# A change to a kernel

A Trainium2 kernel in raw Bass. Each change is traced through the code before it is run; then its result is given, and at the end why.

## The inputs

From the reference program:

~~~python
D_MODEL = 1024
BATCH = 1
SEQ = 256
DEPTH = 2
N_MIXERS = 2
N_HEADS = 4
QK_DIM = D_MODEL // (2 * N_HEADS)
V_DIM = D_MODEL // N_HEADS
CHUNK = 128
GATE_CAP = 15.0
CONV_WIDTH = 3
D_FF = 4 * D_MODEL
EPS = 1e-6
N_MLSTM_LAYERS = (DEPTH + 1) // 2
N_CONV_LAYERS = DEPTH // 2
QK_COLS = N_HEADS * QK_DIM
MLSTM_IN = 2 * QK_COLS + 2 * D_MODEL + 2 * N_HEADS
CONV_IN = 3 * D_MODEL
DEPTH_2 = 1
N_MEM = 256
D_MIX = D_MODEL
RET_WIDTH = D_MIX // 2
RET_HEADS = 4
RET_HEAD_DIM = RET_WIDTH // RET_HEADS
POOL_WIDTH = D_MIX - RET_WIDTH
POOL_WINDOWS = (2, 4, 8, 16)
POOL_GROUP = POOL_WIDTH // len(POOL_WINDOWS)
IN_COLS = 4 * RET_WIDTH + POOL_WIDTH
ROPE_BASE = 10000.0
XA_HEADS = 4
XA_HEAD_DIM = D_MODEL // XA_HEADS
D_FF_2 = ((8 * D_MODEL // 3 + 255) // 256) * 256
_drawn_inputs = setup_inputs
def setup_inputs(seed=0):
    out = dict(first_inputs(seed))
    for name, value in second_inputs(seed + 1).items():
        if name != "x":
            out[name + "_2"] = value
    return out
def setup_inputs(seed=0):
    import zlib
    import numpy as np
    out = dict(_drawn_inputs(seed))
    spreads = {}
    factors = {'mix_norm_g_2': 8.0,
     'ret_gn_g_2': 8.0,
     'pool_scale_2': 3.168,
     'xa_norm_g_2': 8.0,
     'mem_norm_g_2': 8.0,
     'ffn_norm_g_2': 8.0,
     'ffn_conv_b_2': 39.329}
    for name, (base, spread) in spreads.items():
        noise = np.random.default_rng([zlib.crc32(name.encode()), seed]).standard_normal(out[name].shape)
        drawn = base * np.exp(spread * noise) if base else spread * noise
        out[name] = __import__('jax').numpy.asarray(drawn.astype(out[name].dtype))
    for name, factor in factors.items():
        out[name] = (out[name] * factor).astype(out[name].dtype)
    return out
~~~

## The kernel

This version passes the check below. Parts that the changes do not touch are left out, as marked.

~~~python
import math
from contextlib import ExitStack
import numpy as np
import concourse.bass as bass
from concourse import mybir
P = 128
T = 256
TT = T // P
D = 1024
C = D // P
F1 = 4 * D
F2 = ((8 * D // 3 + 255) // 256) * 256
# ... lines 13 to 17 left out
XH = D // NH
# ... lines 19 to 26 left out
HL = 2
PHASES = [
    ("qk", 4, 4, "V"), ("v", 4, 4, "A"), ("o", 4, 4, "V"),
    ("out0", 4, 4, "A"), ("f4", 1, 1, "A"), ("f0", 1, 1, "V"), ("up0", 16, 16, "V"), ("down0", 16, 4, "A"), ("f1", 1, 1, "V"),
    ("cin", 12, 12, "AVV"), ("out1", 4, 4, "A"), ("f5", 1, 1, "A"), ("f2", 1, 1, "V"),
    ("up1", 16, 16, "V"), ("down1", 16, 4, "A"), ("f6", 1, 1, "A"), ("f3", 1, 1, "V"),
    ("rq", 4, 4, "V"), ("ru", 2, 2, "V"), ("rv", 2, 2, "A"), ("rg", 2, 2, "V"), ("out2", 4, 4, "V"),
    ("wq", 4, 4, "V"), ("f7", 1, 1, "A"), ("wo", 4, 4, "V"),
    ("fup", 2 * F2 // 256, 2 * F2 // 256, "V"), ("fdown", F2 // P // 2, 4, "V"),
]
SLAB0, GROUP0, DRAIN = {}, {}, []
_s = _g = 0
_count = {"A": 0, "V": 0}
for _name, _ns, _ng, _eng in PHASES:
    SLAB0[_name], GROUP0[_name] = _s, _g
    for _i in range(_ng):
        _e = _eng[_i % len(_eng)]
        _count[_e] += 1
        DRAIN.append((_e, _count[_e]))
    _s, _g = _s + _ns, _g + _ng
SLABS = _s
PCOL, _c = {}, 0
for _name, _n in [("g00", C), ("g01", C), ("g02", C), ("g03", C), ("g10", C), ("g11", C), ("g12", C), ("g13", C),
                  ("ghn", C), ("wconv", 3 * C), ("gmix", C), ("gret", NH), ("pscale", NH), ("gxa", C), ("gmem", C),
                  ("gffn", C), ("fw", 3 * 2 * F2 // P), ("fb", 2 * F2 // P), ("gfin", C), ("bgates", 2 * NH)]:
# ... lines 52 to 55 left out
FC = F2 // P
NORMS = ["pre", "pre", "post", "pre", "post", "pre", "post", "pre", "post", "pre", "pre", "pre", "last"]
def build(nc, xT, memT, pos, weights, wgate, params, poolw, tri, mask, select, decay, freq, recount, out):
# ... lines 59 to 61 left out
    with ctx:
# ... lines 63 to 72 left out
        def sem(name):
            return ctx.enter_context(nc.semaphore(name))
        raw = [sb(f"raw{i}", [P, SLAB], f32) for i in range(RAW)]
        wH = [sb(f"wH{i}", [P, SLAB], f32r) for i in range(HL)]
        wL = [sb(f"wL{i}", [P, SLAB], f32r) for i in range(HL)]
# ... lines 78 to 82 left out
        rtok = sb("rtok", [P, TT], f32)
# ... lines 84 to 90 left out
        ident = sb("ident", [P, P], f32)
        ones = sb("ones", [P, P], f32)
        Rs = sb("Rs", [P, T], f32)
# ... lines 94 to 99 left out
        sq = [squares[:, i, :, :] for i in range(4)]
# ... lines 101 to 118 left out
        hH = sb("hH", [P, F1 // P, T], f32r, at)
        hL = sb("hL", [P, F1 // P, T], f32r, at)
# ... lines 121 to 210 left out
        pn = ctx.enter_context(nc.psum_tensor("pn", [P, 512], f32))
        pa = ctx.enter_context(nc.psum_tensor("pa", [P, 512], f32))
        pb = ctx.enter_context(nc.psum_tensor("pb", [P, 512], f32))
        pc = ctx.enter_context(nc.psum_tensor("pc", [P, 512], f32))
        bank_of = (pb, pc, pn, pa)
        s_raw = [sem(f"raw_loaded{i}") for i in range(RAW)]
        s_hi, s_lo = sem("weights_hi"), sem("weights_lo")
        s_slab = sem("slab_done")
        s_half = sem("first_half_done")
        s_first = sem("first_half_loaded")
        s_group = sem("glu_group_done")
        s_drain = {"A": sem("drained_act"), "V": sem("drained_dve")}
        s_par, s_cst, s_mem = sem("params_loaded"), sem("ident_and_wgates_loaded"), sem("memory_loaded")
        s_x = [sem(f"x_loaded{i}") for i in range(4)]
        s_set, s_causal = sem("constants_set"), sem("masks_loaded")
        s_xnH, s_xn = sem("xn_hi"), sem("xn_ready")
        s_mmH, s_mm = sem("memory_hi"), sem("memory_ready")
        s_sq, s_sqa = sem("squares"), sem("squares_added")
        s_sum, s_ms, s_r, s_R = sem("sumsq"), sem("mean_sq"), sem("r_ready"), sem("R_done")
        s_Rs = sem("R_kept")
        s_t, s_xadd, s_xaddV = sem("y_scaled"), sem("x_added_pool"), sem("x_added_dve")
        s_dch, s_ach, s_pch = sem("dve_chain"), sem("act_chain"), sem("pool_chain")
        s_mixH, s_mix = sem("mix_hi"), sem("mix_ready")
        s_hs, s_hidH, s_hid = sem("hidden_squared"), sem("hidden_hi"), sem("hidden_ready")
        s_wgs, s_gates, s_gz, s_gt, s_gcap, s_sp = [sem("gates_" + n) for n in (
            "weights_gained", "multiplied", "biased", "tanh", "capped", "softplus")]
        s_cum, s_av, s_avT, s_mrow, s_mT, s_md, s_em = [sem("m_" + n) for n in (
            "log_sums", "a", "a_turned", "row_maxima", "maxima_turned", "minus_m", "exp_minus_m")]
        s_osig = sem("output_gate_sigmoid")
        s_S, s_darg, s_dexp, s_P, s_num, s_numk = [sem("head_" + n) for n in (
            "scores", "exponents", "decays", "probabilities", "numerator", "numerator_kept")]
        s_hms, s_hr, s_hn, s_hT, s_mixf = [sem("head_" + n) for n in ("mean_sq", "r", "normed", "turned", "gated")]
        s_u, s_cv, s_cf = [sem("conv_" + n) for n in ("input", "last_tap", "output")]
        s_pos, s_rc = sem("positions_loaded"), sem("retention_consts_loaded")
        s_trig, s_trigd = sem("angles_ready"), sem("sine_cosine")
        s_rot, s_ropc, s_rops, s_rqk = [sem("rotary_" + n) for n in ("halves_swapped", "cosine_part", "sine_part", "done")]
        s_rS, s_rs, s_rO, s_ro = [sem("ret_" + n) for n in ("scores", "decayed", "output", "output_kept")]
        s_rsum, s_rms, s_rr, s_rR, s_rscaled, s_rsg, s_ry = [sem("ret_" + n) for n in (
            "sumsq", "mean_sq", "r", "R", "scaled", "gate_silu", "gated")]
        s_pool, s_pw, s_pf = [sem("pool_" + n) for n in ("means", "multiplied", "scaled")]
        s_xs, s_xneg, s_xe, s_xpn, s_xT, s_xpT, s_xo = [sem("xa_" + n) for n in (
# ... lines 252 to 257 stand in the diff
            return par[:, PCOL[name] + i:PCOL[name] + i + n]
        def over_pair(ap):
            return ap.rearrange("p (a t) -> p a t", a=1).to_broadcast([P, 2, T])
        def slot(g):
            return po[g % 2]
        def kept_before(norm):
            pre = sum(k == "pre" for k in NORMS[:norm])
            return pre, norm - pre
        def squares_added(norm):
            pre, other = kept_before(norm)
            return 5 * pre + 3 * other
        def group_done(p):
            ends = [(2 * FC * (q + 1) - 1) % 16 for q in range(p + 1)]
            s = SLAB0["fdown"] + (2 * FC * (p + 1) - 1) // 16
            if ends[p] == 15:
                return s_slab, s + 1
            if ends[p] == 7:
                return s_half, s + 1
            return s_group, sum(e % 8 != 7 for e in ends)
        block = ctx.enter_context(nc.Block())
        @block.sync
        def _(sp):
            sp.dma_start(x[:, 0:2, :], xT[:, 0:2, :]).then_inc(s_x[0], 16)
            sp.dma_start(par[:, :], params).then_inc(s_par, 16)
# ... lines 282 to 287 left out
            for dst, src in [(ident[:, :], tri[1, :, :]), (wg[:, :, :], wgate)]:
# ... lines 289 to 303 left out
            sp.wait_ge(s_slab, SLAB0["f6"])
            for dst, src in [(decayt[:, :, :], decay), (poolwt[:, :, :], poolw), (recountt[:, :, :], recount)]:
                sp.dma_start(dst, src).then_inc(s_rc, 16)
            with sp.Fori(stop, SLABS // RAW) as i:
                for j in range(RAW):
                    load(i * RAW + j, j)
            for s in range(SLABS // RAW * RAW, SLABS):
                load(s, s % RAW)
            for p in range(4):
                if p < 3:
                    sp.wait_ge(s_outv, p + 1)
# ... lines 315 to 319 left out
        def _(pe):
            def weights_ready(s, half):
                pe.wait_ge(s_lo, s * 2 + half + 1)
            def slot_free(g):
                if g >= 2:
                    e, n = DRAIN[g - 2]
                    pe.wait_ge(s_drain[e], n)
            def products(psum, n, w, k, aH, aL, ac, start, stop):
                wc = slice(k * 256 + n * P, k * 256 + (n + 1) * P)
                pe.matmul(psum[:, n, 0:T], wH[w][:, wc], aH[:, ac, :], start=start, stop=False)
                pe.matmul(psum[:, n, 0:T], wH[w][:, wc], aL[:, ac, :], start=False, stop=False)
                return pe.matmul(psum[:, n, 0:T], wL[w][:, wc], aH[:, ac, :], start=False, stop=stop)
            def slab(s, w, psum, aH, aL, c0=0, first=True, last=True, ready=None, between={}):
                for k in range(8):
                    if k % 4 == 0:
                        weights_ready(s, k // 4)
                    if ready and k % 2 == 0:
                        pe.wait_ge(ready[0], ready[1] + k // 2 + 1)
                    for n in range(2):
                        mm = products(psum, n, w, k, aH, aL, c0 + k, first and k == 0, last and k == 7)
                    if k == 3:
                        mm.then_inc(s_half, 1)
                    if k in between:
                        between[k]()
                mm.then_inc(s_slab, 1)
            def slab_by_token(s, w, psum, aH, aL, between={}):
                for k in range(8):
                    if k % 4 == 0:
                        weights_ready(s, k // 4)
                    wc = slice(k * 256, k * 256 + 256)
                    for t in range(TT):
# ... lines 351 to 353 left out
                        mm = pe.matmul(psum[:, t, 0:256], aH[:, k, tc], wL[w][:, wc], start=False, stop=k == 7)
                    if k == 3:
                        mm.then_inc(s_half, 1)
                    if k in between:
                        between[k]()
                mm.then_inc(s_slab, 1)
            def phase_slab(name, i, aH, aL, by_token=False, ready=None, between={}):
                s, g = SLAB0[name] + i, GROUP0[name] + i
                slot_free(g)
                if by_token:
                    slab_by_token(s, s % HL, slot(g), aH, aL, between)
                else:
                    slab(s, s % HL, slot(g), aH, aL, ready=ready, between=between)
# ... lines 367 to 370 left out
            def norm_sums(n):
                if n:
                    pre, other = kept_before(n)
                    if NORMS[n - 1] == "pre":
                        pe.wait_ge(s_Rs, pre)
# ... lines 376 to 380 left out
                pe.wait_ge(s_sq, 4 * n + 4)
                for t in range(TT):
                    tc = slice(t * P, t * P + P)
                    squared = [sq[0][:, 0, tc]]
                    if NORMS[n] != "pre":
                        squared += [sq[3][:, 0, tc], sq[3][:, 1, tc]]
                    for k, chunk in enumerate(squared):
                        mm = pe.matmul(pn[:, t:t + 1], chunk, ones[:, 0:1], start=k == 0, stop=k == len(squared) - 1)
                mm.then_inc(s_sum, 1)
            def norm_spread(n):
# ... lines 391 to 393 left out
                r = rmem if n == 1 else rtok
                for t in range(TT):
                    mm = pe.matmul(pn[:, 128 + t * P:128 + (t + 1) * P], r[:, t:t + 1].to_broadcast([P, P]), ident[:, :],
                                   start=True, stop=True)
                mm.then_inc(s_R, 1)
            def norm(n):
                return {2: lambda: norm_sums(n), 5: lambda: norm_spread(n)}
            def scores(h):
                bank, row = (pc, pn) if h % 2 else (pa, pb)
# ... lines 403 to 410 left out
            def numerator(h):
                pe.wait_ge(s_P, NH)
                pe.wait_ge(s_drain["A"], h + 1)
# ... lines 414 to 421 left out
            def turn_head(h):
                pe.wait_ge(s_hn, h + 1)
                if h == 0:
                    pe.wait_ge(s_Rs, 2)
                else:
                    pe.wait_ge(s_mixf, h)
                for e in range(2):
                    for t in range(TT):
                        mm = pe.transpose(pn[:, e * T + t * P:e * T + t * P + P],
                                          hn[h % 2][:, t, e * P:(e + 1) * P], ident[:, :])
                mm.then_inc(s_hT, 1)
            def gates(t, chunks):
                pe.wait_ge(s_wgs, 1)
                for k in chunks:
                    mm = pe.matmul(pa[:, t * 8:t * 8 + 8], x[:, k, t * P:(t + 1) * P], wgs[:, k, :], start=k == 0, stop=k == C - 1)
                if t == TT - 1 and k == C - 1:
                    mm.then_inc(s_gates, 1)
            def log_sums():
# ... lines 440 to 442 left out
                pe.matmul(pa[:, 0:NH], trit[:, :], softp[:, 0, :], start=True, stop=True)
                pe.matmul(pa[:, NH:2 * NH], trit[:, :], softp[:, 1, :], start=True, stop=False)
                pe.matmul(pa[:, NH:2 * NH], ones[:, :], softp[:, 0, :], start=False, stop=True).then_inc(s_cum, 1)
            def turn_a():
                pe.wait_ge(s_av, 1)
                for t in range(TT):
                    mm = pe.transpose(pb[0:NH, t * P:(t + 1) * P], av[:, t, :], ident[:, :])
                mm.then_inc(s_avT, 1)
            def turn_maxima():
                pe.wait_ge(s_mrow, 1)
                pe.wait_ge(s_Rs, 1)
                for t in range(TT):
                    mm = pe.transpose(pn[:, t * NH:(t + 1) * NH], mrow[0][:, P + t * P:P + (t + 1) * P], ident[0:NH, 0:NH])
                mm.then_inc(s_mT, 1)
            def first_scores():
                pe.wait_ge(s_drain["V"], 4)
# ... lines 459 to 461 left out
            for _ in range(14):
                pe.matmul(pn[:, 0:P], ones[:, :], ones[:, :], start=True, stop=True)
# ... lines 464 to 485 left out
            def mlp(layer, feed, n_norm, names):
                up, down = f"up{layer}", f"down{layer}"
                s0, g0 = SLAB0[up], GROUP0[up]
                d0 = DRAIN[g0][1]
# ... lines 490 to 492 left out
                with pe.Fori(0, 3) as i:
                    for j in range(4):
                        pe.wait_ge(s_drain["V"], i * 4 + (d0 + 4 + j - 2))
                        slab(i * 4 + (s0 + 4 + j), (s0 + j) % HL, slot(g0 + j), xnH, xnL)
                s0, g0 = SLAB0[down], GROUP0[down]
                d0 = DRAIN[g0][1]
                with pe.Fori(0, 2) as i:
                    for j in range(2):
                        slot_free(g0 + j)
                        pe.wait_ge(s_drain["A"], i * 2 + (d0 + j - 2))
                        for kk in range(4):
                            b = s0 + 4 * j + kk
                            slab(i * 8 + b, b % HL, slot(g0 + j), hH, hL, c0=8 * kk, first=kk == 0, last=kk == 3,
# ... lines 506 to 513 left out
            def ret_scores(h):
# ... lines 515 to 517 left out
                bank = pc if h % 2 else pa
                pe.matmul(bank[:, 0:T], rk[:, h, 0:P], rq[:, h, :], start=True, stop=True)
                pe.matmul(bank[:, T:T + P], rk[:, h, P:T], rq[:, h, P:T], start=True, stop=True).then_inc(s_rS, 1)
            def ret_values(h):
                pe.wait_ge(s_rs, h + 1)
                pe.wait_ge(s_drain["A"], DRAIN[GROUP0["rv"] + 1][1])
                if h == 1:
                    pe.wait_ge(s_rs, NH)
                if h == 2:
                    pe.wait_ge(s_Rs, kept_before(10)[0])
# ... lines 528 to 533 left out
            def pool_product(j):
# ... lines 535 to 540 left out
                for e in range(2):
                    mm = pe.matmul((pb if j else pa)[:, e * T:(e + 1) * T], poolwt[:, 2 * j + e, :], pooled[:, e, :], start=True, stop=True)
                mm.then_inc(s_pw, 1)
            def head_squares():
                pe.wait_ge(s_ro, NH)
                for h in range(NH):
                    for t in range(TT):
                        mm = pe.matmul(pn[:, h * TT + t:h * TT + t + 1], rosq[:, h, t * P:(t + 1) * P], ones[:, 0:1],
                                       start=True, stop=True)
                mm.then_inc(s_rsum, 1)
            def head_spread(h):
                pe.wait_ge(s_rr, 1)
                bank, c = pc if h >= 2 else pa, h % 2 * T
                for t in range(TT):
                    mm = pe.matmul(bank[:, c + t * P:c + (t + 1) * P], rr8[:, h, t:t + 1].to_broadcast([P, P]), ident[:, :],
                                   start=True, stop=True)
                mm.then_inc(s_rR, 1)
# ... lines 558 to 569 left out
            def xa_scores(h):
                pe.wait_ge(s_drain["V"], DRAIN[GROUP0["wq"] + h][1])
                bank = pn if h % 2 else pa
                if h == 0:
                    pe.wait_ge(s_drain["V"], DRAIN[GROUP0["f3"]][1])
                elif h == 1:
                    pe.wait_ge(s_Rs, kept_before(10)[0] + 1)
                else:
                    pe.wait_ge(s_xe, h - 1)
                for t in range(TT):
                    for c in range(2):
                        mm = pe.matmul(bank[:, t * T:(t + 1) * T], xq[h % 2][:, c, t * P:(t + 1) * P], memk[:, 2 * h + c, :],
                                       start=c == 0, stop=c == 1)
                mm.then_inc(s_xs, 1)
            def xa_turn(h):
# ... lines 585 to 587 left out
                for m in range(TT):
                    for t in range(TT):
                        mm = pe.transpose(pb[:, m * T + t * P:m * T + (t + 1) * P], xpn[h % 2][:, t, m * P:(m + 1) * P],
                                          ident[:, :])
                mm.then_inc(s_xT, 1)
            def xa_values(h):
                pe.wait_ge(s_xpT, h + 1)
                pe.wait_ge(s_drain["A"], DRAIN[GROUP0["f7" if h == 3 else "f6"]][1])
                if h:
                    pe.wait_ge(s_mix, 12 + h)
                for c in range(2):
                    for m in range(TT):
                        mm = pe.matmul(pc[:, c * T:(c + 1) * T], memv[:, m, h * XH + c * P:h * XH + (c + 1) * P],
                                       xpT[h % 2][:, m, :], start=m == 0, stop=m == 1)
                mm.then_inc(s_xo, 1)
            phase_slab("wq", 0, xnH, xnL, ready=(s_xn, 20))
            phase_slab("wq", 1, xnH, xnL, between=norm(10))
            phase_slab("wq", 2, xnH, xnL, between={0: lambda: xa_scores(0), 2: lambda: xa_scores(1)})
            phase_slab("wq", 3, xnH, xnL, between={1: lambda: xa_turn(0), 3: lambda: xa_scores(2), 4: lambda: xa_values(0),
                                                   6: lambda: xa_turn(1)})
            fill(7, {1: lambda: xa_scores(3), 2: lambda: xa_values(1), 4: lambda: xa_turn(2), 6: lambda: xa_values(2)})
            for i in range(4):
                phase_slab("wo", i, mixH, mixL, ready=(s_mix, 12) if i == 0 else None,
                           between={0: lambda: xa_turn(3), 2: lambda: xa_values(3)} if i == 0 else {})
            s0, g0 = SLAB0["fup"], GROUP0["fup"]
            d0 = DRAIN[g0][1]
            phase_slab("fup", 0, xnH, xnL, ready=(s_xn, 24))
            phase_slab("fup", 1, xnH, xnL, between=norm(11))
            with pe.Fori(0, (FT // 2 - 2) // 4) as i:
                for j in range(4):
                    pe.wait_ge(s_drain["V"], i * 4 + (d0 + j))
                    slab(i * 4 + (s0 + 2 + j), (s0 + j) % HL, slot(g0 + j), xnH, xnL)
# ... lines 620 to 626 stand in the diff
                        if at_ % 8 == 0:
                            weights_ready(s, at_ // 8)
                        if g == 0 and k % 2 == 0 and n == 0:
                            pe.wait_ge(s_f, k // 2 + 1)
                        mm = products(slot(g0 + g), n, s % HL, at_ // 2, hH, hL, k, k == 0, k == FC - 1)
                        if at_ == 7:
                            mm.then_inc(s_half, 1)
                        elif at_ == 15:
# ... lines 635 to 642 stand in the diff
                if i is None and b >= SLABS:
                    return
                loaded = 16 * (b // RAW + 1)
                for half in halves:
                    if b == 0 and half == 0:
                        act.wait_ge(s_first, 16)
                    else:
                        act.wait_ge(s_raw[b % RAW], loaded if i is None else i * (16 * turns // RAW) + loaded)
                    if b >= HL:
                        act.wait_ge((s_half, s_slab)[half], b - 1 if i is None else i * turns + (b - 1))
                    hs = slice(half * HALF, (half + 1) * HALF)
                    act.activation(wH[b % HL][:, hs], raw[b % RAW][:, hs], ACT.Copy).then_inc(s_hi, 1)
            chain = [0]
            def link(instruction):
                chain[0] += 1
                instruction.then_inc(s_ach, 1)
                act.wait_ge(s_ach, chain[0])
            def feed_hi(p, gain, ready):
                act.wait_ge(*ready)
                for c in (2 * p, 2 * p + 1):
                    act.activation(xnH[:, c, :], x[:, c, :], ACT.Identity, scale=col(gain, c)).then_inc(s_xnH, 1)
            def feed_squares(p):
                act.activation(sq[p], x[:, 2 * p:2 * p + 2, :], ACT.Square).then_inc(s_sq, 1)
# ... lines 666 to 668 left out
            def mem_pair(p):
                act.wait_ge(s_mem, 16)
                act.wait_ge(s_sum, 1)
                for c in (2 * p, 2 * p + 1):
                    act.activation(memH[:, c, :], mem[:, c, :], ACT.Identity, scale=col("gmem", c)).then_inc(s_mmH, 1)
                act.activation(sq[p], mem[:, 2 * p:2 * p + 2, :], ACT.Square).then_inc(s_sq, 1)
            def keep_R(n, dst):
                act.wait_ge(s_R, n + 1)
                act.activation(dst, pn[:, 128:128 + T], ACT.Copy).then_inc(s_Rs, 1)
            def group(name, i):
                act.wait_ge(s_slab, SLAB0[name] + i + 1)
                return slot(GROUP0[name] + i)
            def keep_values(name, i, dst, r, norm_done):
                psum = group(name, i)
                act.wait_ge(s_r, norm_done)
                for t in range(TT):
                    k = act.activation(dst(t), psum[:, t, 0:256], ACT.Identity, scale=r[:, t:t + 1])
                k.then_inc(s_drain["A"], 1)
            def keep_y(psum, g, gain):
                act.activation(squares[:, g, :, :], psum[:, :, 0:T], ACT.Square).then_inc(s_sq, 1)
                for e in range(2):
                    if isinstance(g, int):
                        dst, by = y[:, 2 * g + e, :], col(gain, 2 * g + e)
                    else:
                        dst, by = y[:, bass.ts(g * 2 + e, 1), :], par[:, bass.ts(g * 2 + (PCOL[gain] + e), 1)]
                    k = act.activation(dst, psum[:, e, 0:T], ACT.Identity, scale=by)
                k.then_inc(s_drain["A"], 1)
            def mix_hi(src, pair, done):
                act.wait_ge(*done)
                act.activation(mixH[:, 2 * pair:2 * pair + 2, :], src, ACT.Copy).then_inc(s_mixH, 1)
            act.wait_ge(s_set, 1)
            act.activation(warm[:, :], ones[:, 0:1], ACT.Square)
# ... lines 701 to 709 left out
            keep_R(0, Rs[:, :])
# ... lines 711 to 713 left out
            act.activation(gt[:, :, :], gz[:, :, :], ACT.Tanh, scale=1.0 / CAP).then_inc(s_gt, 1)
            act.wait_ge(s_gcap, 1)
            link(act.activation(fexp[:, :, :], gcap[:, :, NH:2 * NH], ACT.Exp, scale=-1.0))
# ... lines 717 to 721 left out
            def keep_vx(h):
                keep_values("v", h, lambda t: vx[:, t, h, 0:VD], rtok, 1)
# ... lines 724 to 727 left out
            def gate_o(i):
                act.wait_ge(s_drain["V"], DRAIN[GROUP0["o"] + i][1])
                act.activation(sigo[:, 2 * i:2 * i + 2, :], sigo[:, 2 * i:2 * i + 2, :], ACT.Sigmoid).then_inc(s_osig, 1)
            def keep_numerator(h):
# ... lines 732 to 736 left out
                for t, bank in enumerate((pc, pb)):
                    act.activation(num[h % 2][:, t, :], bank[:, 0:VD + 1], ACT.Copy)
                    k = act.activation(junk[:, :], bank[:, 0:VD], ACT.Square, accum_out=ssq[:, h, t:t + 1])
# ... lines 740 to 760 left out
            keep_R(1, Rm[:, :])
# ... lines 762 to 800 left out
            def mlp(layer, gain, n_norm):
                up, down = f"up{layer}", f"down{layer}"
                s0 = SLAB0[up]
                d0 = DRAIN[GROUP0[up]][1]
                def square(n, i=None):
                    def at(v, m=4):
                        return v if i is None else i * m + v
                    act.wait_ge(s_drain["V"], at(d0 + n))
                    act.activation(hsq[n % 2][:, :, :], hrelu[n % 2][:, :, :], ACT.Square).then_inc(s_hs, 1)
                    act.wait_ge(s_hs, at(16 * layer + n + 1))
                    dst = hH[:, 2 * n:2 * n + 2, :] if i is None else hH[:, bass.ts(i * 4 + n, 2), :]
                    act.activation(dst, hsq[n % 2][:, :, :], ACT.Copy).then_inc(s_hidH, 1)
                for n in range(4):
                    split(s0 + n + 2)
                    if n == 0:
                        keep_R(n_norm, Rs[:, :])
# ... lines 817 to 827 left out
                with act.Fori(0, 2) as i:
                    for j in range(2):
                        for kk in range(4):
                            b = s0 + 4 * j + kk
                            split(b + 2, i, 8, halves=(0,))
                            if kk == 3:
                                act.wait_ge(s_slab, i * 8 + (b + 1))
                                keep_y(slot(GROUP0[down] + j), i * 2 + j, gain)
# ... lines 836 to 841 left out
            for i in range(12):
                split(c0 + i + 2)
                if i == 0:
                    keep_R(5, Rs[:, :])
                j = i // 3
                if i % 3 == 0:
                    psum = group("cin", i)
                    if j:
                        act.wait_ge(s_drain["V"], DRAIN[GROUP0["cin"] + i - 2][1])
                    act.activation(csb[:, :, :], psum[:, :, 0:T], ACT.Copy).then_inc(s_drain["A"], 1)
                elif i % 3 == 1:
                    act.wait_ge(s_u, j + 1)
                    for e in range(2):
                        k = act.activation(conv[:, e, :], upad[:, e, 2:], ACT.Identity, scale=col("wconv", 2 * C + 2 * j + e))
# ... lines 856 to 863 left out
            for i in range(4):
                split(r0 + i + 2)
                if i == 0:
                    keep_R(9, Rs[:, :])
                act.wait_ge(s_drain["V"], DRAIN[GROUP0["rq"] + i][1])
# ... lines 869 to 871 left out
                act.activation(rot[0:64, :, :], src[64:128, :, :], ACT.Copy, scale=-1.0)
                act.activation(rot[64:128, :, :], src[0:64, :, :], ACT.Copy).then_inc(s_rot, 1)
            def keep_o(h):
                act.wait_ge(s_rO, h + 1)
                act.activation(ro[:, h, :], bank_of[h][:, 0:T], ACT.Copy)
                act.activation(rosq[:, h, :], bank_of[h][:, 0:T], ACT.Square).then_inc(s_ro, 1)
            def silu_g(i):
                act.wait_ge(s_drain["V"], DRAIN[GROUP0["rg"] + i][1])
                act.activation(rsg[:, 2 * i:2 * i + 2, :], rsg[:, 2 * i:2 * i + 2, :], ACT.Silu).then_inc(s_rsg, 1)
            def pool_out(j):
# ... lines 882 to 884 left out
                for e in range(2):
                    k = act.activation(yret[:, e, :], (pb if j else pa)[:, e * T:(e + 1) * T], ACT.Identity, scale=col("pscale", 2 * j + e))
# ... lines 887 to 891 left out
            for i in range(2):
                split(u0 + i + 4)
                keep_values("rv", i, lambda t: rv[:, t, i * 256:(i + 1) * 256], rtok, 10)
# ... lines 895 to 904 left out
            def residual(name):
                return lambda p: (s_drain["V"], DRAIN[GROUP0[name] + p][1])
# ... lines 907 to 909 left out
            def softmax(h):
# ... lines 911 to 913 left out
                bank = pn if h % 2 else pa
                for t in range(TT):
                    k = act.activation(xp[h % 2][:, t, :], bank[:, t * T:(t + 1) * T], ACT.Exp, scale=XH ** -0.5,
# ... lines 917 to 920 left out
            def keep_turned(h):
# ... lines 922 to 924 left out
                act.activation(xpT[h % 2][:, :, :], pb[:, :].rearrange("p (m t) -> p m t", m=TT), ACT.Copy).then_inc(s_xpT, 1)
            q0 = SLAB0["wq"]
            split(q0 + 2)
            keep_R(10, Rs[:, :])
# ... lines 929 to 949 left out
            s0, d0 = SLAB0["fup"], DRAIN[GROUP0["fup"]][1]
            side = [cgate, cval]
            wcol, bcol = PCOL["fw"] + 2 * FT, PCOL["fb"]
            def taps(n, i=None):
                def at(v, m=4):
                    return v if i is None else i * m + v
                act.wait_ge(s_drain["V"], at(d0 + n))
# ... lines 957 to 961 left out
                for e in range(2):
# ... lines 963 to 967 left out
                    k = act.activation(side[n % 2][:, e, :], apad[n % 2][:, e, 2:], ACT.Identity, scale=w, bias=b)
                k.then_inc(s_fc, 1)
            def behind(n, i=None):
# ... lines 971 to 975 left out
                else:
                    m = n // 2
                    act.wait_ge(s_fh, at(m + 1, 2))
                    dst = hH[:, 2 * m:2 * m + 2, :] if i is None else hH[:, bass.ts(i * 2 + m, 2), :]
                    act.activation(dst, cval[:, :, :], ACT.Copy).then_inc(s_fH, 1)
            split(s0 + 2)
            keep_R(11, Rs[:, :])
            taps(0)
            split(s0 + 3)
            behind(0)
            taps(1)
            with act.Fori(0, (FT // 2 - 2) // 4) as i:
                for j in range(4):
                    split(s0 + 4 + j, i, 4)
                    behind(1 + j, i)
                    taps(2 + j, i)
            def last_squares(p):
                feed_squares(p)
                for c in (2 * p, 2 * p + 1):
                    k = act.activation(y[:, c, :], x[:, c, :], ACT.Identity, scale=col("gfin", c))
                k.then_inc(s_gained, 1)
            s0 = SLAB0["fdown"]
            behind(FT // 2 - 1)
            for s in range(s0 + 2, SLABS):
                split(s)
                for p in range(4):
# ... lines 1002 to 1010 stand in the diff
            def link(instruction):
                chain[0] += 1
                instruction.then_inc(s_dch, 1)
                dve.wait_ge(s_dch, chain[0])
            def split(b, i=None, turns=0, halves=(0, 1)):
                if i is None and b >= SLABS:
                    return
                for half in halves:
                    hs = slice(half * HALF, (half + 1) * HALF)
                    dve.wait_ge(s_hi, 2 * b + half + 1 if i is None else i * (2 * turns) + (2 * b + half + 1))
                    dve.tensor_tensor(wL[b % HL][:, hs], raw[b % RAW][:, hs], wH[b % HL][:, hs].bitcast(f32), ALU.subtract)\
                        .then_inc(s_lo, 1)
            def feed_pair(n, p, gain):
                for c in (2 * p, 2 * p + 1):
                    dve.wait_ge(s_xnH, C * n + c + 1)
                    k = dve.scalar_tensor_tensor(xnL[:, c, :], x[:, c, :], col(gain, c), xnH[:, c, :].bitcast(f32),
                                                 ALU.mult, ALU.subtract)
                k.then_inc(s_xn, 1)
            def mem_pair(p):
                for c in (2 * p, 2 * p + 1):
                    dve.wait_ge(s_mmH, c + 1)
                    k = dve.scalar_tensor_tensor(memL[:, c, :], mem[:, c, :], col("gmem", c), memH[:, c, :].bitcast(f32),
                                                 ALU.mult, ALU.subtract)
                k.then_inc(s_mm, 1)
            def mean_square(n):
                dve.wait_ge(s_sum, n + 1)
                dve.tensor_scalar(ms[:, :], pn[:, 0:TT], 1.0 / D, EPS, ALU.mult, ALU.add).then_inc(s_ms, 1)
            def group(name, i):
                dve.wait_ge(s_slab, SLAB0[name] + i + 1)
                return slot(GROUP0[name] + i)
            def keep(name, i, dst, R=None):
                psum = group(name, i)
                dve.tensor_tensor(dst, psum[:, :, 0:T], over_pair(Rs[:, :] if R is None else R), ALU.mult)\
                    .then_inc(s_drain["V"], 1)
# ... lines 1045 to 1064 left out
            dve.tensor_tensor(wgs[:, :, :], wg[:, :, :],
                              col("g00", 0, C).rearrange("p (c o) -> p c o", o=1).to_broadcast([P, C, 2 * NH]), ALU.mult)\
                .then_inc(s_wgs, 1)
            split(2, halves=(1,))
            dve.wait_ge(s_Rs, 1)
# ... lines 1070 to 1072 left out
            for t in range(TT):
                k = dve.scalar_tensor_tensor(gz[:, t, :], pa[:, t * 8:t * 8 + 8], rtok[:, t:t + 1], col("bgates", 0, 2 * NH),
                                             ALU.mult, ALU.add)
# ... lines 1076 to 1083 left out
            sums = pa[:, 0:TT * NH].rearrange("p (t h) -> p t h", t=TT)
            dve.tensor_copy(nb[:, :, :], sums)
            dve.wait_ge(s_gcap, 1)
            dve.tensor_tensor(av[:, :, :], gcap[:, :, 0:NH], sums, ALU.add).then_inc(s_av, 1)
# ... lines 1088 to 1101 left out
            def exponents(h):
# ... lines 1103 to 1105 left out
                row = pn if h % 2 else pb
                dve.tensor_tensor(dargs[:, 0:T], maskt[:, :], row[:, 0:T], ALU.subtract)
                dve.tensor_tensor(dargs[:, T:T + P], maskt[:, 0:P], row[:, P:T], ALU.subtract).then_inc(s_darg, 1)
            def probabilities(h):
                dve.wait_ge(s_dexp, h + 1)
                dve.scalar_tensor_tensor(prob[h][:, :], (pc if h % 2 else pa)[:, 0:T + P], QK ** -0.5, dexp[:, :], ALU.mult, ALU.mult)\
                    .then_inc(s_P, 1)
            def normalise(h):
# ... lines 1114 to 1121 left out
                dve.tensor_scalar(hms[:, h, :], hms[:, h, :], EPS, None, ALU.add).then_inc(s_hms, 1)
# ... lines 1123 to 1129 left out
            def gated(h):
# ... lines 1131 to 1134 left out
                for e in range(2):
                    k = dve.scalar_tensor_tensor(mixf[:, e, :], pn[:, e * T:(e + 1) * T], col("ghn", 2 * h + e),
# ... lines 1137 to 1140 left out
            def fill_keys(h):
                dve.wait_ge(s_Rs, 2)
# ... lines 1143 to 1147 left out
            dve.tensor_tensor(mdiff[:, :, :], nb[:, :, :], pn[:, 0:TT * NH].rearrange("p (t h) -> p t h", t=TT), ALU.subtract)\
# ... lines 1149 to 1187 left out
            def boundary(n, post, filler, feeds, gain, key):
# ... lines 1189 to 1195 left out
                dve.wait_ge(s_R, n + 1)
                def scale(p):
                    ys = y[:, 2 * p:2 * p + 2, :]
                    dve.tensor_tensor(ys, ys, over_pair(pn[:, 128:128 + T]), ALU.mult).then_inc(s_t, 1)
                def add(p):
                    dve.wait_ge(s_t, 4 * post + p + 1)
                    xs, ys = x[:, 2 * p:2 * p + 2, :], y[:, 2 * p:2 * p + 2, :]
                    dve.tensor_tensor(xs, xs, ys, ALU.add).then_inc(s_xaddV, 1)
                scale(0)
                add(0)
                scale(1)
                scale(2)
                feed_pair(feeds, 0, gain)
                scale(3)
                add(2)
# ... lines 1211 to 1219 left out
            def norm_and_split(n, s):
# ... lines 1221 to 1223 left out
                dve.wait_ge(s_Rs, kept_before(n)[0] + 1)
            def mlp(layer, n_norm):
                up, down = f"up{layer}", f"down{layer}"
                s0 = SLAB0[up]
                def hidden(n, i=None):
                    dve.wait_ge(s_hidH, 16 * layer + n + 1 if i is None else i * 4 + (16 * layer + n + 1))
                    hs = slice(2 * n, 2 * n + 2) if i is None else bass.ts(i * 4 + n, 2)
                    dve.tensor_tensor(hL[:, hs, :], hsq[n % 2][:, :, :], hH[:, hs, :].bitcast(f32), ALU.subtract)\
                        .then_inc(s_hid, 1)
                def relu(n, i=None):
                    dve.wait_ge(s_slab, s0 + n + 1 if i is None else i * 4 + (s0 + n + 1))
                    dve.scalar_tensor_tensor(hrelu[n % 2][:, :, :], slot(GROUP0[up] + n)[:, :, 0:T], 0.0, over_pair(Rs[:, :]),
                                             ALU.max, ALU.mult).then_inc(s_drain["V"], 1)
# ... lines 1237 to 1259 left out
            dve.tensor_tensor(R2[:, :], Rs[:, :], Rs[:, :], ALU.mult)
# ... lines 1261 to 1263 left out
            for i in range(12):
                j = i // 3
                if i % 3 == 1:
                    psum = group("cin", i)
                    dve.wait_ge(s_drain["A"], DRAIN[GROUP0["cin"] + i - 1][1])
                    if j:
                        dve.wait_ge(s_u, j)
                    dve.tensor_tensor(cx[:, :, :], psum[:, :, 0:T], csb[:, :, :], ALU.mult).then_inc(s_drain["V"], 1)
                    dve.wait_ge(s_drain["V"], DRAIN[GROUP0["cin"] + i][1])
                    dve.tensor_tensor(upad[:, :, 2:], cx[:, :, :], over_pair(R2[:, :]), ALU.mult).then_inc(s_u, 1)
# ... lines 1274 to 1279 left out
                if i % 3 == 1:
                    dve.wait_ge(s_cv, j + 1)
                    for tap in (1, 0):
                        for e in range(2):
                            k = dve.scalar_tensor_tensor(conv[:, e, :], upad[:, e, tap:tap + T], col("wconv", tap * C + 2 * j + e),
                                                         conv[:, e, :], ALU.mult, ALU.add)
                        link(k)
                if i % 3 == 2:
                    dve.wait_ge(s_drain["V"], DRAIN[GROUP0["cin"] + i][1])
# ... lines 1289 to 1301 left out
            for i in range(4):
# ... lines 1303 to 1306 left out
                dve.wait_ge(s_drain["V"], DRAIN[GROUP0["rq"] + i][1])
# ... lines 1308 to 1311 left out
                dve.tensor_tensor(ropc[:, :, :], dst, over_pair(cost[:, :]), ALU.mult).then_inc(s_ropc, 1)
            def decayed(h):
                dve.wait_ge(s_rS, h + 1)
                dve.wait_ge(s_rc, 48)
                bank = pc if h % 2 else pa
                dve.tensor_tensor(rs[h][:, 0:T], bank[:, 0:T], decayt[:, h, :], ALU.mult)
                dve.tensor_tensor(rs[h][:, T:T + P], bank[:, T:T + P], decayt[:, h, 0:P], ALU.mult).then_inc(s_rs, 1)
            def ret_scaled(hp):
                bank = pc if hp else pa
                dve.wait_ge(s_rR, 2 * hp + 2)
                for e in range(2):
                    k = dve.scalar_tensor_tensor(ro[:, 2 * hp + e, :], ro[:, 2 * hp + e, :], col("gret", 2 * hp + e),
# ... lines 1324 to 1350 left out
            dve.tensor_scalar(rms8[:, :, :], pn[:, 0:NH * TT].rearrange("p (h t) -> p h t", h=NH), 1.0 / RH, EPS, ALU.mult,
                              ALU.add).then_inc(s_rms, 1)
# ... lines 1353 to 1362 left out
            def residual(name, i):
                psum = group(name, i)
                dve.tensor_tensor(x[:, 2 * i:2 * i + 2, :], x[:, 2 * i:2 * i + 2, :], psum[:, :, 0:T], ALU.add)\
                    .then_inc(s_drain["V"], 1)
# ... lines 1367 to 1370 left out
            def row_max(h):
                dve.wait_ge(s_xs, h + 1)
                bank = pn if h % 2 else pa
# ... lines 1374 to 1385 left out
            def keep_query(h):
# ... lines 1387 to 1389 left out
                dve.tensor_tensor(xq[h % 2][:, :, :], psum[:, :, 0:T], over_pair(Rs[:, :]), ALU.mult).then_inc(s_drain["V"], 1)
# ... lines 1391 to 1420 left out
            s0, d0 = SLAB0["fup"], DRAIN[GROUP0["fup"]][1]
            side = [cgate, cval]
            def scaled(n, i=None):
                def at(v):
                    return v if i is None else i * 4 + v
                dve.wait_ge(s_slab, at(s0 + n + 1))
                dve.tensor_tensor(apad[n % 2][:, :, 2:], slot(GROUP0["fup"] + n)[:, :, 0:T], over_pair(Rs[:, :]), ALU.mult)\
                    .then_inc(s_drain["V"], 1)
            def convolve(n, i=None):
# ... lines 1430 to 1432 left out
                for tap in (1, 0):
                    for e in range(2):
                        t = PCOL["fw"] + tap * FT + 2 * n + e
                        w = par[:, t:t + 1] if i is None else par[:, bass.ts(i * 8 + t, 1)]
                        c = side[n % 2][:, e, :]
                        k = dve.scalar_tensor_tensor(c, apad[n % 2][:, e, tap:tap + T], w, c, ALU.mult, ALU.add)
                    k.then_inc(s_fcd, 1)
                    if tap:
                        dve.wait_ge(s_fcd, at(2 * n + 1, 8))
            for a in apad:
                k = dve.memset(a[:, :, 0:2], 0.0)
            link(k)
            norm_and_split(11, s0 + 2)
            scaled(0)
            convolve(0)
            scaled(1)
            split(s0 + 3)
            convolve(1)
            with dve.Fori(0, (FT // 2 - 2) // 4) as i:
                for j in range(4):
                    scaled(2 + j, i)
                    split(s0 + 4 + j, i, 4)
                    convolve(2 + j, i)
# ... lines 1456 to 1472 stand in the diff
            def link(instruction):
                chain[0] += 1
                instruction.then_inc(s_pch, 1)
                pool.wait_ge(s_pch, chain[0])
            def add_squares(n):
                for p in (1, 2):
                    pool.wait_ge(s_sq, 4 * n + p + 1)
                    if p == 2:
                        pool.wait_ge(s_sqa, squares_added(n) + 1)
                    pool.tensor_tensor(sq[0], sq[0], sq[p], ALU.add).then_inc(s_sqa, 1)
                pool.wait_ge(s_sqa, squares_added(n) + 2)
                pool.tensor_tensor(sq[0][:, 0, :], sq[0][:, 0, :], sq[0][:, 1, :], ALU.add).then_inc(s_sqa, 1)
                if NORMS[n] == "pre":
                    pool.wait_ge(s_sq, 4 * n + 4)
                    for e in range(2):
                        pool.wait_ge(s_sqa, squares_added(n) + 3 + e)
                        pool.tensor_tensor(sq[0][:, 0, :], sq[0][:, 0, :], sq[3][:, e, :], ALU.add).then_inc(s_sqa, 1)
            def factor(n):
                r = rmem if n == 1 else rtok
                pool.wait_ge(s_ms, n + 1)
                pool.tensor_tensor(r[:, :], ms[:, :], minus_half[:, 0:TT], ALU.pow).then_inc(s_r, 1)
            def norm(n):
                add_squares(n)
                factor(n)
            def add_to_x(n):
                for p in (1, 3):
                    pool.wait_ge(s_t, 4 * n + p + 1)
                    xs = x[:, 2 * p:2 * p + 2, :]
                    pool.tensor_tensor(xs, xs, y[:, 2 * p:2 * p + 2, :], ALU.add).then_inc(s_xadd, 1)
            def angles():
# ... lines 1503 to 1511 left out
                for turns in (0.25, 0.0):
                    whole = sint
                    link(pool.tensor_scalar(whole[:, :], ang[:, :], 1 / two_pi, turns, ALU.mult, ALU.add))
                    link(pool.tensor_scalar(whole[:, :], whole[:, :], big, None, ALU.add))
# ... lines 1516 to 1521 left out
                link(pool.tensor_scalar(turn[:, :], turn[:, :], math.pi / 2, 3.1415925, ALU.add, ALU.min))
# ... lines 1523 to 1536 left out
            for i in range(4):
# ... lines 1538 to 1541 left out
                pool.tensor_tensor(rops[:, :, :], rot[:, :, :], over_pair(sint[:, :]), ALU.mult).then_inc(s_rops, 1)
                pool.wait_ge(s_rops, i + 1)
                pool.wait_ge(s_ropc, i + 1)
                pool.tensor_tensor(dst, ropc[:, :, :], rops[:, :, :], ALU.add).then_inc(s_rqk, 1)
            pool.wait_ge(s_rqk, 4)
            for j in range(2):
                pool.wait_ge(s_drain["V"], DRAIN[GROUP0["ru"] + j][1])
# ... lines 1549 to 1551 left out
                for e in range(2):
                    w = WINDOWS[2 * j + e]
                    src, back, k = upl[j][:, e, :], 1, 0
                    while back < w:
                        link(pool.tensor_tensor(sl[k][:, PADW:], src[:, PADW:], src[:, PADW - back:PADW - back + T], ALU.add))
# ... lines 1557 to 1566 left out
            def product(m, i=None):
# ... lines 1568 to 1574 left out
                pool.tensor_tensor(hL[:, hs, :], cval[:, :, :], hH[:, hs, :].bitcast(f32), ALU.subtract).then_inc(s_f, 1)
# ... lines 1576 to 1580 left out
            pool.wait_ge(s_Rs, kept_before(13)[0] + 1)
            pool.wait_ge(s_gained, 4)
            pool.tensor_tensor(y[:, 6:8, :], y[:, 6:8, :], over_pair(Rs[:, :]), ALU.mult).then_inc(s_outp, 1)
# ... lines 1584 to 1654 left out
~~~

## The check

Each version is built for the chip and then run in the instruction-level simulator with its race detector on. The run must end, and the outputs must be finite and agree with the reference within bounds. A version can fail by a data race, a semaphore race, a deadlock, NaN or inf, wrong values, a read of memory that it has not written, or a refusal by the build. The simulator fills memory that was never written with NaN and refuses most reads of bytes that still belong to an earlier tile.

## Change 1, to the kernel above

~~~diff
--- before.py
+++ after.py
@@ -252,6 +252,8 @@
             "scores", "minus_max", "exp", "normed", "turned", "turned_kept", "output")]
         s_fc, s_fcd, s_fs, s_fh, s_fH, s_f = [sem("glu_" + n) for n in (
             "last_tap", "other_taps", "silu", "product", "hi", "ready")]
+        s_Rp = sem("R_for_pool")
+        s_lastn, s_lastx = sem("last_group_first_half_done"), sem("last_chunks_added")
         s_gained = sem("output_gained")
         s_outv, s_outp, s_out = sem("output_ready_dve"), sem("output_ready_pool"), sem("output_stored")
         def col(name, i=0, n=1):
@@ -620,7 +622,7 @@
             s0, g0 = SLAB0["fdown"], GROUP0["fdown"]
             for g in range(4):
                 slot_free(g0 + g)
-                for k in range(FC):
+                for k in range(FC - 8 if g == 3 else FC):
                     for n in range(2):
                         tile = (g * FC + k) * 2 + n
                         s, at_ = s0 + tile // 16, tile % 16
@@ -635,8 +637,18 @@
                             mm.then_inc(s_slab, 1)
                         elif k == FC - 1 and n == 1:
                             mm.then_inc(s_group, 1)
+            s = SLABS - 1
+            for n in range(2):
+                for k in range(8):
+                    if n == 0 and k % 4 == 0:
+                        weights_ready(s, k // 4)
+                    mm = products(slot(g0 + 3), n, s % HL, k, hH, hL, FC - 8 + k, False, k == 7)
+                mm.then_inc(s_slab if n else s_lastn, 1)
             norm_sums(12)
             norm_spread(12)
+            for t in range(TT):
+                mm = pe.matmul(pa[:, t * P:(t + 1) * P], rtok[:, t:t + 1].to_broadcast([P, P]), ident[:, :], start=True, stop=True)
+            mm.then_inc(s_Rp, 1)
         @block.scalar
         def _(act):
             def split(b, i=None, turns=0, halves=(0, 1)):
@@ -1002,9 +1014,16 @@
                     if (44 * (p + 1) - 1) // 16 == s - 2 - s0:
                         act.wait_ge(s_drain["V"], DRAIN[GROUP0["fdown"] + p][1])
                         last_squares(p)
-            act.wait_ge(s_drain["V"], DRAIN[GROUP0["fdown"] + 3][1])
-            last_squares(3)
-            keep_R(12, Rs[:, :])
+            for e in range(2):
+                act.wait_ge(s_lastx, e + 1)
+                c = 6 + e
+                k = act.activation(sq[3][:, e, :], x[:, c, :], ACT.Square)
+                if e:
+                    k.then_inc(s_sq, 1)
+                k = act.activation(y[:, c, :], x[:, c, :], ACT.Identity, scale=col("gfin", c))
+            k.then_inc(s_gained, 1)
+            act.wait_ge(s_Rp, 1)
+            act.activation(Rs[:, :], pa[:, 0:T], ACT.Copy).then_inc(s_Rs, 1)
         @block.vector
         def _(dve):
             chain = [0]
@@ -1456,17 +1475,20 @@
             s0 = SLAB0["fdown"]
             for s in range(s0 + 2, SLABS + 2):
                 split(s)
-                for p in range(4):
+                for p in range(3):
                     if (44 * (p + 1) - 1) // 16 == s - 2 - s0:
                         dve.wait_ge(*group_done(p))
                         xs = x[:, 2 * p:2 * p + 2, :]
                         dve.tensor_tensor(xs, xs, slot(GROUP0["fdown"] + p)[:, :, 0:T], ALU.add).then_inc(s_drain["V"], 1)
+            for e in range(2):
+                dve.wait_ge(*((s_slab, SLABS) if e else (s_lastn, 1)))
+                dve.tensor_tensor(x[:, 6 + e, :], x[:, 6 + e, :], slot(GROUP0["fdown"] + 3)[:, e, 0:T], ALU.add).then_inc(s_lastx, 1)
             mean_square(12)
-            dve.wait_ge(s_Rs, kept_before(13)[0] + 1)
+            dve.wait_ge(s_R, 13)
             for p in range(3):
                 dve.wait_ge(s_gained, p + 1)
                 ys = y[:, 2 * p:2 * p + 2, :]
-                dve.tensor_tensor(ys, ys, over_pair(Rs[:, :]), ALU.mult).then_inc(s_outv, 1)
+                dve.tensor_tensor(ys, ys, over_pair(pn[:, 128:128 + T]), ALU.mult).then_inc(s_outv, 1)
         @block.gpsimd
         def _(pool):
             chain = [0]
~~~

### Trace

1. The hunks in order.
- Hunk 1 declares `s_Rp`, `s_lastn`, `s_lastx`.
- Hunk 2 (PE): group g == 3 of "fdown" runs `FC - 8` chunks in the old loop.
- Hunk 3 (PE): the last slab runs n-outer into `slot(g0 + 3)`, incrementing `s_lastn`, then `s_slab`; after `norm_spread(12)` two matmuls write `pa[:, 0:256]` and increment `s_Rp`.
- Hunk 4 (ACT): chunks 6 and 7 are squared and gained singly behind `s_lastx`; `Rs` is copied from `pa`, not `pn`.
- Hunk 5 (DVE): group 3 is added to `x` per chunk; the final scaling waits on `s_R` and reads `pn[:, 128:384]`.

2. Numbers. F2 = ((2730 + 255) // 256) * 256 = 2816, FC = 22, 44 tiles per group, 176 tiles, 11 slabs, which matches `F2 // P // 2` = 11. Group 3 spans tiles 132 to 175. The shortened loop has k = 0..13, tiles 132 to 159. Tile 135 (at_ 7) increments `s_half`, 143 `s_slab`, 151 `s_half`, 159 (at_ 15 of slab s0 + 9) `s_slab`. The cut falls on a slab boundary, leaving tiles 160 to 175 = slab s0 + 10 = `SLABS - 1`.

3. Weights and operands of the new block. The old call passed `at_ // 2` as weight index; for tile 160 + 2j + n that is j, with activation chunk 14 + j. The new call passes `k` and `FC - 8 + k` = 14..21: the same pairs. `weights_ready(s, 0)` stands before n = 0, k = 0 and `weights_ready(s, 1)` before k = 4; the n = 1 pass follows both on the PE queue. The `s_f` waits sit under `g == 0` and are untouched.

4. Accumulation. Both n groups open with `start` at k == 0 in the old loop and continue with `False`; `stop` comes at new k == 7. Could n = 1's start clear n = 0's bits? That interleave is unchanged. The Trainium skill's "PSUM — Partial Sum Buffer" states that a second start in the same bank and quadrant makes the first group overwrite its partial sum. The passing code has n = 0 and n = 1 both starting at k = 0 and is correct, so `po[..][:, 0]` and `po[..][:, 1]` lie in different banks. The bank count agrees: four `[P, 512]` tensors plus two slots of two banks make 8. The allocation of `po` is left out.

5. Removed increments. The last slab no longer increments `s_half` at tile 167. ACT's `split` waits `s_half >= b - 1` with b at most `SLABS - 1`, so at most `SLABS - 2`; the count reaches `SLABS - 1` at tile 151. `group_done(p)` ends are 43 % 16 = 11, 87 % 16 = 7, 131 % 16 = 3, 175 % 16 = 15. p = 1 waits `s_half >= s0 + 6` (tile 87), p = 0 and 2 wait `s_group` 1 and 2. All are still supplied. `s_slab` reaches `SLABS` on the final n = 1 matmul, which is the value DVE waits for at e = 1.

6. The removed `s_drain["V"]` increment for group 3: its printed consumer, `act.wait_ge(s_drain["V"], DRAIN[GROUP0["fdown"] + 3][1])`, is removed too. Does ACT's loop wait for it? It runs s from s0 + 2 to `SLABS - 1` = s0 + 10, so s - 2 - s0 reaches 8; the p values trigger at 2, 5, 8, 10, so p = 3 never triggers. `slot_free(g0 + 3)` needs group 1's drain only. SP's printed wait is `s_outv` for p < 3; its lines 315 to 319 are left out.

7. DVE reading the slot while PE writes. At e = 0 DVE waits `s_lastn >= 1` and reads `slot[:, 0, 0:T]` while PE still writes `slot[:, 1, 0:T]`. By step 4 these are different banks, so no bank conflict arises. The "TensorE: Matmul & The Clock Gate" page states that matmuls start and end in program order, so the increment on n = 0's last matmul covers every earlier write to that bank. Each add has one PSUM input and writes float32 `x`. The two adds touch different chunks, 6 and 7.

8. ACT on chunks 6 and 7. `s_lastx >= 1` precedes reading `x[:, 6]`, `>= 2` precedes `x[:, 7]`; both increments come from DVE in order, so each value has one meaning. `s_sq` gets one increment, on the e = 1 square, making 4 * 12 + 4 = 52, which `norm_sums(12)` waits for before reading `sq[3][:, 0]` and `sq[3][:, 1]`. The e = 0 square carries no increment, but it is earlier on ACT's strict FIFO queue, the pattern in which a last instruction signals for a run of independent writes. Writes over old contents of `sq[3]` and `y[:, 6:8]` now follow `s_lastx`, itself behind all but eight product triples of "fdown", far after norm 11. `s_gained` reaches 4 on the last `y` write, as Pool expects.

9. New write to `pa`. Who last used `pa`? `xa_scores(2)`, read by `row_max` on DVE and `softmax` on ACT. PE's later waits (`s_xpT` in `xa_values`, `s_lo` in `weights_ready`, `s_drain["V"]`, `s_sq` at 52) are on instructions those engines issue afterwards, so the reads are over. The operands `rtok[:, t:t + 1]` and `ident` match `norm_spread(12)`, directly before on the same queue; its wait lines 391 to 393 are left out, and any wait there also holds back these matmuls. Each has `start=True, stop=True` over 128 columns: the second start clears bits, not data, so columns 0:128 survive. The result equals `pn[:, 128:384]`.

10. ACT waits `s_Rp >= 1`, then reads `pa[:, 0:T]` and writes `Rs`. No other engine touches `pa` afterwards. The old readers of `Rs` are DVE's `scaled` calls, followed on DVE by the `s_lastx` increments that ACT has waited on. `s_Rs` gets one increment as before, so Pool's `kept_before(13)[0] + 1` is met: 8 "pre" norms plus 1 = 9.

11. DVE reading `pn` directly. `s_R >= 13` is the value `keep_R(12)` used (n + 1). PE's writes to `pn` are `norm_sums(12)`, behind which DVE waits `s_sum >= 13`, then `norm_spread(12)`. After `s_R` reaches 13 PE writes only `pa`. ACT no longer reads `pn`, since `keep_R(12)` is gone, so DVE is alone on that bank. The form `over_pair(pn[:, 128:128 + T])` is one PSUM input with `ys` in SBUF, legal for VectorE. `s_gained >= p + 1` still precedes each `ys` read.

12. Cycle check. PE: `s_lastn`, `s_slab`; DVE: `s_lastx`; ACT: `s_sq`; PE: `s_sum`; DVE: `s_ms`; Pool: `s_r`; PE: `s_R`, `s_Rp`; ACT: `s_Rs`. DVE's p = 2 add and last `split` come before the `s_lastn` wait and need nothing later. The chain is linear. Three semaphores are added to 110, under the 256 on the core, of which some are reserved; the builder's own limit is not printed.

13. Weighing. No step led to a fault. The riskiest new access is DVE's read of `slot[:, 0, 0:T]` during PE's n = 1 pass, closed by `dve.wait_ge(s_lastn, 1)` and by the separate banks inferred in step 4. Second is the `pa` write, closed by the waits of steps 9 and 10. The version is expected to pass; a remaining risk would show as a data race.

Verdict before the run: it passes the check (chance of passing: 85 in 100).

### Result

The version passed the check.

## Why change 1 passed

A near version failed with a data race:

~~~text
PsumBankConflict: PSUM bank conflict (core 0): DVE READ(pn) and the earlier Activation READ(pn) both use PSUM bank 4, partitions 0-31, and nothing orders them: the earlier instruction is Activation instruction #731 and engine DVE is only synchronized with Activation instructions through #729.
Prior Instruction I-8455 : ACT Activation wait:S[R_done]>=13 out=[dt.float32@Rs_72_set:[[256, 128], [1, 256]]] in=[dt.float32@pn_set+128:[[512, 128], [1, 256]], 0, 1, 0] func=ActivationFunctionType.Copy  update:S[R_kept]++1
[cut]
~~~

From that version to this one:

~~~diff
--- before.py
+++ after.py
@@ -253,4 +253,5 @@
         s_fc, s_fcd, s_fs, s_fh, s_fH, s_f = [sem("glu_" + n) for n in (
             "last_tap", "other_taps", "silu", "product", "hi", "ready")]
+        s_Rp = sem("R_for_pool")
         s_lastn, s_lastx = sem("last_group_first_half_done"), sem("last_chunks_added")
         s_gained = sem("output_gained")
@@ -646,4 +647,7 @@
             norm_sums(12)
             norm_spread(12)
+            for t in range(TT):
+                mm = pe.matmul(pa[:, t * P:(t + 1) * P], rtok[:, t:t + 1].to_broadcast([P, P]), ident[:, :], start=True, stop=True)
+            mm.then_inc(s_Rp, 1)
         @block.scalar
         def _(act):
@@ -1019,5 +1023,6 @@
                 k = act.activation(y[:, c, :], x[:, c, :], ACT.Identity, scale=col("gfin", c))
             k.then_inc(s_gained, 1)
-            keep_R(12, Rs[:, :])
+            act.wait_ge(s_Rp, 1)
+            act.activation(Rs[:, :], pa[:, 0:T], ACT.Copy).then_inc(s_Rs, 1)
         @block.vector
         def _(dve):
~~~

The change moved DVE's final scaling onto `pn[:, 128:128 + T]` behind `dve.wait_ge(s_R, 13)` and dropped the wait on `s_Rs`. In the original kernel that wait put DVE behind ACT's `keep_R(12, Rs[:, :])`, and DVE read `Rs` in SBUF, not `pn`.

The near version kept `keep_R(12, Rs[:, :])`. ACT and DVE were both released by `s_R >= 13` and read `pn` with nothing between them. The message shows the ACT side: I-8455 waits `S[R_done]>=13`, reads `pn_set+128` and writes `Rs`. The message names the DVE side only as "DVE READ(pn)", later than the ACT copy; in the code DVE's only reads of `pn` after `s_R` reaches 13 are the `over_pair(pn[:, 128:128 + T])` multiplies.

The rule comes from the Trainium skill's "PSUM — Partial Sum Buffer" and agrees with the message: two engines on one bank and quadrant collide, reads against reads included, giving an error status and wrong data.

This version gives ACT its own copy. PE repeats the spread into `pa`, increments `s_Rp`, and ACT runs `act.wait_ge(s_Rp, 1)` before copying `pa[:, 0:T]` to `Rs`. After `s_R` reaches 13, PE writes `pa` only, ACT reads `pa` and DVE alone reads `pn`. The chip was not run.

The trace in hindsight. The forecast was right. Step 11 decided it: with `keep_R(12)` gone, DVE is alone on `pn`, which is what the near version lacked. Step 13 ranked the slot read and the `pa` write above that access.

Step 5's values, "at most `SLABS - 2`" for the wait and `SLABS - 1` for the count at tile 151, hold on recount. Step 10's count holds too: `NORMS` has 2 + 1 + 1 + 1 + 3 = 8 "pre" entries.

Step 4 inferred the banks of `po` from left-out lines; steps 6 and 9 named left-out waits. The pass settles these for the simulator.

To carry over. When a read is moved from an SBUF copy to the PSUM tensor it came from, list every engine released by the same semaphore value that touches that bank and quadrant, readers included; give each its own bank or quadrant, or put something between them that orders them, such as a wait.
